# A change to a kernel

A Trainium2 kernel in raw Bass. Each change is traced through the code before it is run; then its result is given, and at the end why.

## The inputs

From the reference program:

~~~python
D_MODEL = 1024
BATCH = 1
SEQ = 256
DEPTH = 2
N_A_LAYERS = DEPTH // 2
N_B_LAYERS = DEPTH - N_A_LAYERS
N_META = 16
EPS = 1e-6
NEG_INF = -1e30
D_FF = 2816
GLA_HEADS = 4
GLA_DK = D_MODEL // 2 // GLA_HEADS
GLA_DV = D_MODEL // GLA_HEADS
GLA_QK = GLA_HEADS * GLA_DK
GLA_V = GLA_HEADS * GLA_DV
GLA_RANK = 16
GLA_TAU = 16.0
GLA_IN = 2 * GLA_QK + 2 * GLA_V + GLA_RANK
CHUNK = 64
N_Q_HEADS = 16
N_KV_HEADS = 4
HEAD_DIM = 64
GROUP = N_Q_HEADS // N_KV_HEADS
WINDOW = 128
ROT_DIM = HEAD_DIM // 4
ROPE_THETA = 500000.0
DEPTH_2 = 1
HG_HEADS = 4
HG_DK = 128
HG_DV = 128
HG_KEY_WIDTH = HG_HEADS * HG_DK
HG_WIDTH = HG_HEADS * HG_DV
HG_CHUNK = 64
MB_HEADS = 8
MB_DH = 64
MB_WIDTH = MB_HEADS * MB_DH
MB_BLOCK = 256
MB_TOPK = 3
MB_QCHUNK = 16
REL_BUCKETS = 32
REL_MAX_DIST = 128
N_GROUPS = 4
EXPERTS_PER_GROUP = 8
N_EXPERTS = N_GROUPS * EXPERTS_PER_GROUP
TOP_K = 2
EXPERT_HIDDEN = 512
MOE_BLOCK = 128
DN_ALPHA = (2.0 * DEPTH_2) ** 0.25
DN_BETA = (8.0 * DEPTH_2) ** -0.25
def setup_inputs(seed=0):
    out = dict(first_inputs(seed))
    for name, value in second_inputs(seed + 1).items():
        if name != "x":
            out[name + "_2"] = value
    return out
def setup_inputs(seed=0):
    import zlib
    import numpy as np
    out = dict(_drawn_inputs(seed))
    spreads = {}
    factors = {'gla_norm': 2.706,
     'kv_norm': 3.182,
     'swa_sinks': 8.0,
     'b_in_2': 8.0,
     'lb_logits_2': 7.995,
     'hg_norm_g_2': 3.565,
     'rel_bias_2': 3.22,
     'b_group_2': 38.335,
     'b_expert_2': 24.197,
     'ln2_b_2': 2.809}
    for name, (base, spread) in spreads.items():
        noise = np.random.default_rng([zlib.crc32(name.encode()), seed]).standard_normal(out[name].shape)
        drawn = base * np.exp(spread * noise) if base else spread * noise
        out[name] = __import__('jax').numpy.asarray(drawn.astype(out[name].dtype))
    for name, factor in factors.items():
        out[name] = (out[name] * factor).astype(out[name].dtype)
    return out
~~~

## The kernel

This version passes the check below. Parts that the changes do not touch are left out, as marked.

~~~python
from contextlib import ExitStack
import numpy as np
import concourse.bass as bass
from concourse import mybir
F32 = mybir.dt.float32
F32R = mybir.dt.float32r
I32 = mybir.dt.int32
U32 = mybir.dt.uint32
ALU = mybir.AluOpType
ACT = mybir.ActivationFunctionType
AX = mybir.AxisListType.X
P = 128
D = 1024
KT = D // P
SEQ = 256
META = 16
TA = SEQ + META
FF = 2816
FT = FF // P
EPS = 1e-6
# ... lines 21 to 23 left out
NEG = -1e30
# ... lines 25 to 29 left out
RAW = 2
PARTS = 4
UNIT = 2 * KT * P
OUT_UNIT = FT * P
HALF = OUT_UNIT // 2
# ... lines 35 to 48 left out
def constants():
# ... lines 50 to 54 left out
    part = np.where(d < 8, i + 8, i - 8)
# ... lines 56 to 71 left out
    own = np.where(t <= s, 0, NEG)
# ... lines 73 to 89 left out
class Stream:
    def __init__(self):
        self.n = 0
    def take(self, n):
        first, self.n = self.n, self.n + n
        return first
class Tiles:
    def __init__(self, uses, banks, n):
        self.banks, self.base = banks, {b: uses[b] for b in banks}
        for i in range(n):
            uses[banks[i % len(banks)]] += 1
    def at(self, i, it=0, body=0):
        b = self.banks[i % len(self.banks)]
        return b, self.base[b] + i // len(self.banks) + it * (body // len(self.banks))
def two_blocks(nc, xT, w_units, w_out_units, w_gate_up, w_down, table, levels, params, rows, out):
    ctx = ExitStack()
    with ctx:
        def sb(name, shape, dt=F32):
            return ctx.enter_context(nc.sbuf_tensor(name, shape, dt))
        def sem(name):
            return ctx.enter_context(nc.semaphore(name))
# ... lines 111 to 113 left out
        zg = sb("zg", [P, KT * TA])
        sq = sb("sq", [P, 2, TA])
        acc = sb("acc", [P, TA])
        var = sb("var", [P, TA])
        std = sb("std", [P, TA])
        rs = sb("rs", [P, TA])
        kT = sb("kT", [P, 2, TA])
        vs = sb("vs", [P, 3, 256])
        small = sb("small", [P, 320])
        cst = sb("cst", [P, NC_COLS])
        par = sb("par", [P, NP_COLS])
        halfg = sb("halfg", [P, 96])
# ... lines 126 to 128 left out
        with before_moe as early:
            def eb(name, shape, dt=F32):
                return early.enter_context(nc.sbuf_tensor(name, shape, dt))
            raw = eb("raw", [P, RAW * OUT_UNIT])
            w_hi = eb("w_hi", [P, PARTS * HALF], F32R)
            w_lo = eb("w_lo", [P, PARTS * HALF], F32R)
            with ExitStack() as ffn_only:
                hid_hi = ffn_only.enter_context(nc.sbuf_tensor("hid_hi", [P, FT * TA], F32R))
                hid_lo = ffn_only.enter_context(nc.sbuf_tensor("hid_lo", [P, FT * TA], F32R))
# ... lines 138 to 141 left out
        ps = [ctx.enter_context(nc.psum_tensor(f"ps{b}", [P, 512], F32)) for b in range(8)]
        bias_rows = nc.dram_tensor("bias_rows", [8, P * 384], F32, kind="Internal").ap()
        def C(name, a=0, b=None, parts=slice(0, P)):
            at, n = C_COLS[name]
            return cst[parts, at + a:at + (n if b is None else b)]
# ... lines 147 to 158 left out
        def tile(buf, m, t, w=TA):
            return buf[:, m * w:m * w + t]
# ... lines 161 to 228 left out
        consts_in, params_in, x_in, levels_in, rows_in, ln2_in = (
            sem(n) for n in ("consts_in", "params_in", "x_in", "levels_in", "rows_in", "ln2_in"))
        bias_out, bias_in, out_stored = sem("bias_out"), sem("bias_in"), sem("out_stored")
        full = [sem(f"full{b}") for b in range(8)]
        evac = [sem(f"evac{b}") for b in range(8)]
        landed = [sem(f"landed{s}") for s in range(RAW)]
        hi_made, lo_made, hw_made = sem("hi_made"), sem("lo_made"), sem("hw_made")
        e_landed = [sem(f"e_landed{s}") for s in range(2 * EXP_UNITS)]
        half_begun = sem("half_begun")
        exp_begun = sem("exp_begun")
# ... lines 239 to 244 stand in the diff
        act_chain, dve_chain = sem("act_chain"), sem("dve_chain")
        soft_made, decay_in, decay_made = (sem(n) for n in ("soft_made", "decay_in", "decay_made"))
        q_roped, neg_max, exp_made, p_ready = (sem(n) for n in ("q_roped", "neg_max", "exp_made", "p_ready"))
        lb_in, lb_exp = sem("lb_in"), sem("lb_exp")
        hg_arg, hg_ln, lvl_in, lvl_exp, lvl_ready = (
            sem(n) for n in ("hg_arg", "hg_ln", "lvl_in", "lvl_exp", "lvl_ready"))
        ln_in, centred, ln_squared, x2_ready = (sem(n) for n in ("ln_in", "centred", "ln_squared", "x2_ready"))
        route_in, route_exp, m_ready, table_ready = (
            sem(n) for n in ("route_in", "route_exp", "m_ready", "table_ready"))
        p_made, pw_made, pw_turned, parts_made, moved = (
            sem(n) for n in ("p_made", "pw_made", "pw_turned", "parts_made", "moved"))
        y_zeroed, silu_made, y_done = (sem(n) for n in ("y_zeroed", "silu_made", "y_done"))
        fin_centred, fin_squared, fin_var, fin_std, out_ready = (
# ... lines 258 to 263 stand in the diff
            plan[f"out{n}"] = (units.take(KT), Tiles(uses, MAIN, KT))
        def tiles(name, banks, n):
            plan[name] = Tiles(uses, banks, n)
        tiles("stat0", [7], 1)
        tiles("bias", [4, 5, 6], 8)
# ... lines 269 to 282 left out
        plan["gout"] = (units.take(4), Tiles(uses, MAIN, 8))
        tiles("stat3", [7], 1)
        tiles("stat4", [7], 1)
        ffn_plan(1)
        tiles("stat5", [7], 1)
        tiles("stat6", [7], 1)
        plan["ks"] = (units.take(1), Tiles(uses, MAIN, 2))
        tiles("krot", [4, 5], 2)
        plan["vs"] = (units.take(1), Tiles(uses, MAIN, 3))
        ffn_plan(2)
        tiles("stat7", [7], 1)
        tiles("stat8", [7], 1)
        plan["sq"] = (units.take(4), Tiles(uses, MAIN, 8))
        tiles("qrot", [4, 5], 8)
        tiles("ss", MAIN, 32)
# ... lines 298 to 324 left out
        N_UNITS = units.n
# ... lines 326 to 330 left out
        for key, val in plan.items():
# ... lines 332 to 334 left out
            first = val[0]
# ... lines 336 to 347 left out
        for kind, _, first, n in runs:
            for u in range(first, first + n):
                is_out[u] = bool(kind)
        def half_size(u):
            return HALF if is_out[u] else UNIT // 2
        def raw_slot(u, a, n):
            return raw[:, (u % RAW) * OUT_UNIT + a:(u % RAW) * OUT_UNIT + a + n]
        def part(w, c, a, n):
            return w[:, (c % PARTS) * HALF + a:(c % PARTS) * HALF + a + n]
        @block.sync
        def _(sp):
            sp.dma_start(h[:, :], xT).then_inc(x_in, 16)
            sp.dma_start(par[:, :], params).then_inc(params_in, 16)
            def load(kind, row, u, it=0):
                n = OUT_UNIT if kind else UNIT
                src = (w_out_units if kind else w_units)[bass.ds(row + RAW * it, 1), :, :]
# ... lines 364 to 366 left out
            for kind, row, first, n in runs:
# ... lines 368 to 372 left out
                row, first, n = row + head, first + head, n - head
# ... lines 374 to 378 left out
            def load_expert(e, slot, wait=None):
                for i in range(EXP_UNITS):
                    if wait is not None:
                        sp.wait_ge(exp_begun, wait + i)
                    if i < 4:
                        src = w_gate_up[bass.ds(e, 1), 2 * P * i:2 * P * (i + 1), :]
                    else:
                        src = w_down[bass.ds(e, 1), 2 * P * (i - 4):2 * P * (i - 3), :]
                    at = slot * EXP_UNITS + i
                    sp.dma_start(ring[:, at * UNIT:(at + 1) * UNIT].rearrange("p (k n) -> p k n", k=2),
                                 src.rearrange("a (k p) n -> p (a k) n", p=P)).then_inc(e_landed[at], 16)
# ... lines 390 to 400 left out
        def _(pool):
            for i in (5, 6, 7):
                pool.wait_ge(evac[plan["bias"].at(i)[0]], plan["bias"].at(i)[1] + 1)
# ... lines 404 to 409 left out
            for i in range(8):
                src = bias_rows[i, 127:127 + P * 383].rearrange("(p n) -> p n", p=P)[:, 0:SEQ]
                pool.dma_start(b_bias[:, i * SEQ:(i + 1) * SEQ], src).then_inc(bias_in, 16)
# ... lines 413 to 419 left out
        def _(pe):
            def mm(out_ap, lhsT, rhs, start, stop):
                return nc.tensor.matmul(out_ap, lhsT, rhs, start=start, stop=stop, skip_group_check=True)
# ... lines 423 to 425 left out
            def free(t):
                if not isinstance(t[1], int) or t[1] > 0:
                    pe.wait_ge(evac[t[0]], t[1])
                return ps[t[0]]
            def taken(t):
                pe.wait_ge(evac[t[0]], t[1] + 1)
            def arrive(u, j, it=0):
                c = 2 * u + j
                pe.wait_ge(lo_made, c + 1 + 2 * RAW * it)
                return c
            def three(out_ap, hi, lo, moving_hi, moving_lo, start, stop):
# ... lines 437 to 443 stand in the diff
                        c = arrive(u, j // (n_tiles // 2), it)
                    bank = free(t)
                    for k in range(kt):
                        a = (j % (n_tiles // 2) * kt + k) * P
                        x = slice((at + k) * TA, (at + k) * TA + w)
                        if x_base is not None and j == 0:
                            pe.wait_ge(x_ready, x_base + k + 1)
                        first, m = three(bank[:, 0:w], part(w_hi, c, a, P), part(w_lo, c, a, P),
                                         src[0][:, x], src[1][:, x], k == 0, k == kt - 1)
# ... lines 453 to 459 stand in the diff
                    for k in range(KT):
                        if k % 4 == 0:
                            c = arrive(u, k // 4)
                        x = slice(k * TA + a, k * TA + a + n)
                        first, m = three(bank[0:n, 0:256], src[0][:, x], src[1][:, x],
                                         part(w_hi, c, k % 4 * 256, 256), part(w_lo, c, k % 4 * 256, 256),
                                         k == 0, k == KT - 1)
# ... lines 467 to 513 stand in the diff
                stat(0, TA)
                for i in range(8):
                    t = plan["bias"].at(i)
                    bank = free(t)
# ... lines 518 to 534 stand in the diff
                bank = free(t)
                mm(bank[:, 0:TA], W("w_gate", i * GDK, (i + 1) * GDK, slice(0, RANK)), g_lr[0:RANK, :],
                   True, True).then_inc(full[t[0]], 1)
# ... lines 538 to 554 left out
            for i in range(GH):
# ... lines 556 to 559 left out
                turn(bank[0:META, 256:384], g_kw[:, i * TA + SEQ:(i + 1) * TA]).then_inc(full[t[0]], 1)
# ... lines 561 to 587 left out
            for i in range(GH):
                taken(plan["o"].at(2 * i + 1))
                t = plan["gst"].at(i)
                bank = free(t)
                mm(bank[:, 0:TA], C("ones"), tile(g_sq, 2 * i, TA), True, False)
# ... lines 593 to 614 stand in the diff
                    taken(plan["sq"][1].at(i))
                    t = plan["qrot"].at(i)
# ... lines 617 to 626 stand in the diff
                S, TT, V = (plan[x] for x in names)
                def scores(g):
                    done(g)
# ... lines 630 to 650 left out
                for g in range(groups):
                    if g + 1 < groups:
                        scores(g + 1)
                    for u in range(4):
# ... lines 655 to 657 left out
                        pe.wait_ge(p_ready, first + 4 * g + u + 1)
# ... lines 659 to 668 left out
            attend(("ss", "sT", "sv"), 8, 0, a_p, TA, a_pT,
                   lambda g, hs, n: s_q[hs, g * SEQ + n * P:g * SEQ + (n + 1) * P],
                   lambda g, hs, key, size: kT[hs, g // 4, key:key + size],
                   lambda g, b, key, size: vs[0:size, key // P, (2 * (g // 4) + b) * 64:(2 * (g // 4) + b) * 64 + 64],
                   lambda n: swa_segs[n],
# ... lines 674 to 683 stand in the diff
                if LEVELS[n]:
                    pe.wait_ge(lvl_ready, n + 1)
                for p in range(2):
# ... lines 687 to 730 left out
            for i in range(4):
# ... lines 732 to 734 left out
                mm(bank[:, 0:SEQ], C("ones"), b_sq[:, i * SEQ:(i + 1) * SEQ], True, True).then_inc(full[t[0]], 1)
# ... lines 736 to 859 left out
        def _(act):
            chain, ahead = [0], [0]
            def did(ins):
                ins.then_inc(act_chain, 1)
                chain[0] += 1
            def own():
                act.wait_ge(act_chain, chain[0])
# ... lines 867 to 887 stand in the diff
            def operands(n, w, gain_of, also=None):
                for m in range(KT):
                    if n:
                        act.wait_ge(h_ready, 8 * (n // 2 - 1) + m + 1)
                    if also is not None:
                        high(m, tile(h, m, w), w, hid_hi, scale=also(m))
# ... lines 894 to 899 stand in the diff
            def root(t, src, dst):
                act.wait_ge(evac[t[0]], t[1] + 1)
# ... lines 902 to 921 stand in the diff
                    tg = T.at(2 * j, it, 4)
                    act.wait_ge(evac[tg[0]], tg[1] + 1)
                    nc.scalar.activation(tile(sg, j, w), tile(sg, j, w), ACT.Silu).then_inc(gate_silu, 1)
                with act.Fori(0, FT // 2 - 1) as it:
# ... lines 926 to 937 stand in the diff
            split_to(plan["in0"][0] + 1)
            act.wait_ge(lb_in, 2)
            nc.scalar.activation(small[:, 0:8], small[:, 0:8], ACT.Exp).then_inc(lb_exp, 1)
# ... lines 941 to 961 left out
            nc.scalar.activation(g_e2, g_e1, ACT.Ln, bias=C("ones", 0, 1)).then_inc(soft_made, 1)
            act.wait_ge(decay_in, 1)
            nc.scalar.activation(g_e0, g_b, ACT.Exp, scale=1.0 / 16).then_inc(decay_made, 1)
            nc.scalar.activation(g_e1, g_b, ACT.Exp, scale=-1.0 / 16).then_inc(decay_made, 1)
            act.wait_ge(decay_in, 2)
            nc.scalar.activation(g_e2, g_e2, ACT.Exp, scale=1.0 / 16).then_inc(decay_made, 1)
# ... lines 968 to 1054 left out
            for i in range(4):
# ... lines 1056 to 1059 left out
                nc.scalar.activation(b_kf[:, i * SEQ:(i + 1) * SEQ], bank[:, 0:SEQ], ACT.Sigmoid, scale=-1.0,
                                     bias=small[:, 12 + i:13 + i]).then_inc(evac[t[0]], 1)
# ... lines 1062 to 1079 left out
            for i in range(4):
# ... lines 1081 to 1083 left out
                nc.scalar.activation(b_a[:, i * SEQ:(i + 1) * SEQ], bank[:, 0:SEQ], ACT.Copy).then_inc(evac[t[0]], 1)
# ... lines 1085 to 1088 left out
            h3 = h[:, :].rearrange("p (m t) -> p m t", m=KT)[:, :, 0:SEQ]
            z3 = zg[:, :].rearrange("p (m t) -> p m t", m=KT)[:, :, 0:SEQ]
            act.wait_ge(centred, 1)
            nc.scalar.activation(z3, h3, ACT.Square).then_inc(ln_squared, 1)
            root(plan["lnvar"].at(0), var[:, 0:SEQ], std[:, 0:SEQ])
            for i in range(4):
                t = plan["xtok"].at(i)
                nc.scalar.activation(m_x[:, (i // 2) * D + (i % 2) * 512:(i // 2) * D + (i % 2) * 512 + 512],
                                     filled(t)[:, :], ACT.Copy).then_inc(evac[t[0]], 1)
# ... lines 1098 to 1104 left out
            nc.scalar.activation(m_xT, filled(t)[:, :], ACT.Copy).then_inc(evac[4], 1)
            with act.Fori(0, n_pairs) as pair:
                for s in range(2):
# ... lines 1108 to 1110 left out
                    nc.scalar.activation(m_sg, ps[5][:, 0:256], ACT.Silu).then_inc(silu_made, 1)
                    act.wait_ge(full[6], E_BASE[6] + b + 1)
                    nc.scalar.activation(m_hT, ps[6][:, 0:256], ACT.Copy).then_inc(ht_made, 1)
                    nc.scalar.activation(m_pT, ps[6][:, 256:512], ACT.Copy).then_inc(evac[6], 1)
                    act.wait_ge(full[4], E_BASE[4] + b + 1)
                    nc.scalar.activation(m_xT, ps[4][:, :], ACT.Copy).then_inc(evac[4], 1)
# ... lines 1117 to 1121 left out
            nc.scalar.activation(small[:, 104:106], small[:, 102:104], ACT.Sqrt).then_inc(fin_std, 1)
            for p in range(2):
                act.wait_ge(out_ready, p + 1)
                act.dma_start(out[0, p * P:(p + 1) * P, :], m_o[:, p * D:(p + 1) * D]).then_inc(out_stored, 16)
# ... lines 1126 to 1132 stand in the diff
                chain[0] += 1
                return chain[0]
            def own(c=None):
                dve.wait_ge(dve_chain, chain[0] if c is None else c)
            def then(ins):
                did(ins)
                own()
            def filled(t):
                dve.wait_ge(full[t[0]], t[1] + 1)
# ... lines 1142 to 1157 stand in the diff
            def to_x(m, src, w):
                dst = tile(x_hi, m, w), tile(x_lo, m, w)
                then(v.tensor_copy(dst[0], src))
                low_part(dst, src).then_inc(x_ready, 1)
            def add_square(n, m, w):
                q = 8 * (n // 2) + m
                dve.wait_ge(sq_made, q + 1)
# ... lines 1165 to 1171 stand in the diff
                v.tensor_scalar(mid, bank[:, 0:w], 1.0 / mean_of, eps, ALU.mult, ALU.add).then_inc(evac[t[0]], 1)
                stds[0] += 1
# ... lines 1174 to 1180 stand in the diff
                src = tile(h, m, w) if src is None else src
                hi = tile(dst[0], m, w).bitcast(F32)
                if factor is None:
                    e = v.tensor_tensor(tile(dst[1], m, w), src, hi, ALU.subtract)
                else:
                    e = v.scalar_tensor_tensor(tile(dst[1], m, w), src, factor, hi, ALU.mult, ALU.subtract)
                e.then_inc(x_ready, 1)
# ... lines 1188 to 1221 stand in the diff
                    tg, tu = T.at(2 * j, it, 4), T.at(2 * j + 1, it, 4)
                    at = it * (2 * TA) + j * TA
                    cols = slice(at, at + w) if isinstance(it, int) else bass.ds(at, w)
                    g, x = tile(sg, j, w), tile(hw, j, w)
                    dve.wait_ge(full[tg[0]], tg[1] + 1)
                    v.tensor_tensor(g, ps[tg[0]][:, 0:w], rs[:, 0:w], ALU.mult).then_inc(evac[tg[0]], 1)
                    dve.wait_ge(full[tu[0]], tu[1] + 1)
                    v.tensor_tensor(x, ps[tu[0]][:, 0:w], rs[:, 0:w], ALU.mult).then_inc(evac[tu[0]], 1)
                    mine(tu)
                    dve.wait_ge(gate_silu, FT * n + 2 * it + j + 1)
                    v.tensor_tensor(hid_hi[:, cols], x, g, ALU.mult)
# ... lines 1233 to 1246 stand in the diff
            did(v.tensor_tensor(small[:, 0:4], l0, small[:, 8:12], ALU.subtract))
            v.tensor_tensor(small[:, 4:8], l1, small[:, 8:12], ALU.subtract).then_inc(lb_in, 1)
            v.tensor_scalar(halfg[:, :], W("gains"), 0.5, None, ALU.mult).then_inc(lb_in, 1)
# ... lines 1250 to 1256 stand in the diff
            sum_squares(TA)
            split_to(plan["in0"][0] + 1)
            inverse_rms(0, TA)
# ... lines 1260 to 1271 left out
            for i in range(8):
                t = plan["r"][1].at(i)
                split_to(plan["r"][0] + i // 2 + 1)
                v.tensor_tensor(tile(g_r, i, TA), filled(t)[:, 0:TA], rs[:, :], ALU.mult).then_inc(evac[t[0]], 1)
                if i == 1:
# ... lines 1277 to 1282 stand in the diff
                        v.tensor_scalar(tile(g_b, n, TA), filled(t)[:, 0:TA], W("b_gate", n, n + 1), None, ALU.add)\
                            .then_inc(evac[t[0]], 1)
            mine(plan["gate"].at(3))
# ... lines 1286 to 1298 left out
            v.tensor_tensor(e4[:, :, SEQ:TA], b4[:, :, TA - 1:TA].to_broadcast([P, GH, META]), b4[:, :, SEQ:TA],
                            ALU.subtract).then_inc(decay_in, 1)
# ... lines 1301 to 1359 left out
            for i in range(GH):
                r = tile(g_kw, i, TA)
                stds[0] += 1
                dve.wait_ge(std_made, stds[0])
# ... lines 1364 to 1381 left out
            for i in range(2):
                t = plan["ks"][1].at(i)
                v.tensor_tensor(tile(s_kraw, i, TA), filled(t)[:, 0:TA], rs[:, :], ALU.mult).then_inc(evac[t[0]], 1)
            split_to(plan["in2"][0])
            for i in range(2):
                t = plan["krot"].at(i)
                bank = filled(t)
                v.tensor_tensor(tile(s_krot, i, TA), bank[:, 0:TA], C("sin"), ALU.mult).then_inc(evac[t[0]], 1)
# ... lines 1390 to 1399 left out
            def rotate(i):
# ... lines 1401 to 1406 left out
                v.tensor_tensor(x, bank[:, 0:SEQ], C("sin", 0, SEQ), ALU.mult).then_inc(evac[t[0]], 1)
# ... lines 1408 to 1410 left out
            for j in range(4):
                split_to(plan["sq"][0] + j + 1)
                for i in (2 * j, 2 * j + 1):
# ... lines 1414 to 1419 stand in the diff
            rotate(6)
            rotate(7)
            def attend(names, groups, first, pb, pitch, widths, mask_of, sinks, between=None):
# ... lines 1423 to 1444 left out
                for g in range(groups):
# ... lines 1446 to 1448 left out
                    dve.wait_ge(exp_made, first + g + 1)
# ... lines 1450 to 1469 left out
            for i in range(8):
                last = v.tensor_tensor(b_bias[:, i * SEQ:(i + 1) * SEQ], b_bias[:, i * SEQ:(i + 1) * SEQ], C("ninf"), ALU.add)
# ... lines 1472 to 1497 left out
            for n in range(8):
# ... lines 1499 to 1504 left out
                if n < 7:
                    last = v.tensor_tensor(d3[:, :, 1, :], b3[:, :, 1, :], ref, ALU.subtract)
                else:
                    last = v.tensor_copy(d3[:, :, 1, :], b3[:, :, 1, :])
# ... lines 1509 to 1578 left out
            h3 = h[:, :].rearrange("p (m t) -> p m t", m=KT)[:, :, 0:SEQ]
# ... lines 1580 to 1823 left out
~~~

## The check

Each version is built for the chip and then run in the instruction-level simulator with its race detector on. The run must end, and the outputs must be finite and agree with the reference within bounds. A version can fail by a data race, a semaphore race, a deadlock, NaN or inf, wrong values, a read of memory that it has not written, or a refusal by the build. The simulator fills memory that was never written with NaN and refuses most reads of bytes that still belong to an earlier tile.

## Change 1, to the kernel above

~~~diff
--- before.py
+++ after.py
@@ -239,6 +239,7 @@
         ht_made, w_taken, yhi_made = sem("ht_made"), sem("w_taken"), sem("yhi_made")
         sq_made, sq_used, std_made = sem("sq_made"), sem("sq_used"), sem("std_made")
         squared, sums_made = sem("squared"), sem("sums_made")
+        eps_set, eps_made, turned_back = sem("eps_set"), sem("eps_made"), sem("turned_back")
         xhi_made, scaled = sem("xhi_made"), sem("scaled")
         gate_silu, hid_made = sem("gate_silu"), sem("hid_made")
         x_ready, h_ready = sem("x_ready"), sem("h_ready")
@@ -258,6 +259,7 @@
             sem(n) for n in ("fin_centred", "fin_squared", "fin_var", "fin_std", "out_ready"))
         units, uses = Stream(), [0] * 8
         MAIN = [0, 1, 2, 3]
+        G_INDEX = {0: 0, 1: 2, 2: 3, 3: 5}
         plan = {}
         def ffn_plan(n):
             plan[f"in{n}"] = (units.take(FT), Tiles(uses, MAIN, 2 * FT))
@@ -437,7 +439,24 @@
                 first = mm(out_ap, hi, moving_hi, start, False)
                 mm(out_ap, hi, moving_lo, False, False)
                 return first, mm(out_ap, lo, moving_hi, False, stop)
-            def project(u, T, i, src, w, it=0, body=0, kt=KT, n_tiles=2, at=0, x_base=None):
+            def project_as_made(u, T, i, src, w, x_base):
+                ts = [T.at(i), T.at(i + 1)]
+                cs = [arrive(u, j) for j in range(2)]
+                banks = [free(t) for t in ts]
+                for k in range(KT):
+                    x = slice(k * TA, k * TA + w)
+                    pe.wait_ge(x_ready, x_base + k + 1)
+                    for j in range(2):
+                        first, m = three(banks[j][:, 0:w], part(w_hi, cs[j], k * P, P), part(w_lo, cs[j], k * P, P),
+                                         src[0][:, x], src[1][:, x], k == 0, k == KT - 1)
+                        if (k, j) in ((0, 0), (KT - 1, 1)):
+                            first.then_inc(half_begun, 1)
+                        if k == KT - 1:
+                            m.then_inc(full[ts[j][0]], 1)
+            def project(u, T, i, src, w, it=0, body=0, kt=KT, n_tiles=2, at=0, x_base=None, between=None):
+                if x_base is not None and n_tiles == 2:
+                    project_as_made(u, T, i, src, w, x_base)
+                    return
                 for j in range(n_tiles):
                     t = T.at(i + j, it, body)
                     if j % (n_tiles // 2) == 0:
@@ -453,7 +472,9 @@
                         if j % (n_tiles // 2) == 0 and k == 0:
                             first.then_inc(half_begun, 1)
                     m.then_inc(full[t[0]], 1)
-            def project_tokens(u, T, i, src, spans):
+                    if j == 0 and between is not None:
+                        between()
+            def project_tokens(u, T, i, src, spans, between=None):
                 for j, (a, n) in enumerate(spans):
                     t = T.at(i + j)
                     bank = free(t)
@@ -467,47 +488,58 @@
                         if (j, k) in ((0, 0), (len(spans) - 1, 4)):
                             first.then_inc(half_begun, 1)
                     m.then_inc(full[t[0]], 1)
+                    if j == 0 and between is not None:
+                        between()
+            def stat_begin(n, w):
+                t = plan[f"stat{n}"].at(0)
+                bank = free(t)
+                pe.wait_ge(sq_used, 7 * (n // 2 + 1))
+                mm(bank[:, 0:w], C("ones"), acc[:, 0:w], True, False)
+            def stat_end(n, w):
+                t = plan[f"stat{n}"].at(0)
+                pe.wait_ge(sq_made, 8 * (n // 2 + 1))
+                mm(ps[t[0]][:, 0:w], C("ones"), sq[:, 1, 0:w], False, True).then_inc(full[t[0]], 1)
             def stat(n, w, columns=False):
                 t = plan[f"stat{n}"].at(0)
-                if n % 2:
-                    pe.wait_ge(sq_used, 8 * (n // 2 + 1))
-                else:
-                    pe.wait_ge(sums_made, n // 2 + 1)
+                pe.wait_ge(sums_made, n // 2 + 1)
                 bank = free(t)
-                m = mm(bank[:, 0:w], C("ones"), acc[:, 0:w], True, True)
+                for i in range(2):
+                    m = mm(bank[:, 0:w], C("ones"), tile(zg, i, w), i == 0, i == 1)
                 if columns:
                     for s, (a, size) in enumerate(((0, P), (P, P), (SEQ, META))):
-                        m = mm(bank[0:size, 300 + s:301 + s], acc[:, a:a + size], C("ones", 0, 1), True, True)
+                        for i in range(2):
+                            m = mm(bank[0:size, 300 + s:301 + s], zg[:, i * TA + a:i * TA + a + size],
+                                   C("ones", 0, 1), i == 0, i == 1)
                 m.then_inc(full[t[0]], 1)
             X, HID = (x_hi, x_lo), (hid_hi, hid_lo)
             def ffn(n, x_base, w, between=None):
                 u0, T = plan[f"in{n}"]
                 project(u0, T, 0, X, w, x_base=x_base)
-                if between is not None:
-                    between()
-                project(u0 + 1, T, 2, X, w)
+                project(u0 + 1, T, 2, X, w, between=between)
                 with pe.Fori(1, FT // RAW) as it:
                     for j in range(RAW):
                         project(u0 + j, T, 2 * j, X, w, it, 2 * RAW)
                 u1, T = plan[f"out{n}"]
-                with pe.Fori(0, KT // 4) as it2:
-                    for j in range(4):
-                        t = T.at(j, it2, 4)
-                        bank = free(t)
-                        if j == 0:
-                            pe.wait_ge(hid_made, FT * (n + 1) - 1)
-                        for k in range(FT):
-                            if j == 0 and k == FT - 1:
-                                pe.wait_ge(hid_made, FT * (n + 1))
-                            if k % (FT // 2) == 0:
-                                c = arrive(u1 + j, k // (FT // 2), 2 * it2)
-                            a = k % (FT // 2) * P
-                            x = slice(k * TA, k * TA + w)
-                            first, m = three(bank[:, 0:w], part(w_hi, c, a, P), part(w_lo, c, a, P),
-                                             hid_hi[:, x], hid_lo[:, x], k == 0, k == FT - 1)
-                            if k % (FT // 2) == 0:
-                                first.then_inc(half_begun, 1)
-                        m.then_inc(full[t[0]], 1)
+                for j in range(KT):
+                    t = T.at(j)
+                    bank = free(t)
+                    if j == 0:
+                        pe.wait_ge(hid_made, FT * (n + 1) - 1)
+                    for k in range(FT):
+                        if j == 0 and k == FT - 1:
+                            pe.wait_ge(hid_made, FT * (n + 1))
+                        if j == KT - 1 and k == FT // 2 - 1:
+                            stat_begin(2 * G_INDEX[n] + 1, w)
+                        if k % (FT // 2) == 0:
+                            c = arrive(u1 + j, k // (FT // 2))
+                        a = k % (FT // 2) * P
+                        x = slice(k * TA, k * TA + w)
+                        first, m = three(bank[:, 0:w], part(w_hi, c, a, P), part(w_lo, c, a, P),
+                                         hid_hi[:, x], hid_lo[:, x], k == 0, k == FT - 1)
+                        if k % (FT // 2) == 0:
+                            first.then_inc(half_begun, 1)
+                    m.then_inc(full[t[0]], 1)
+                stat_end(2 * G_INDEX[n] + 1, w)
             def first_stat():
                 pe.wait_ge(consts_in, 16)
                 pe.wait_ge(params_in, 16)
@@ -518,17 +550,15 @@
                     mm(bank[:, 0:384], W("rel_bias", i, i + 1, slice(0, 32)).to_broadcast([32, P]),
                        C("onehot", 0, 384, slice(0, 32)), True, True).then_inc(full[t[0]], 1)
             ffn(0, 0, TA, first_stat)
-            stat(1, TA)
             u0, T = plan["r"]
             project(u0, T, 0, X, TA, x_base=8)
-            stat(2, TA, True)
             t = plan["lr"].at(0)
             bank = free(t)
             for k in range(KT):
                 m = mm(bank[0:RANK, 0:TA], W("w_lr", k * RANK, (k + 1) * RANK), h[:, k * TA:(k + 1) * TA],
                        k == 0, k == KT - 1)
             m.then_inc(full[t[0]], 1)
-            project(u0 + 1, T, 2, X, TA)
+            project(u0 + 1, T, 2, X, TA, between=lambda: stat(2, TA, True))
             taken(plan["lr"].at(0))
             for i in range(GH):
                 t = plan["gate"].at(i)
@@ -593,22 +623,20 @@
                 mm(bank[:, 0:TA], C("ones"), tile(g_sq, 2 * i + 1, TA), False, True).then_inc(full[t[0]], 1)
             u0, T = plan["gout"]
             for j in range(4):
-                project(u0 + j, T, 2 * j, X, TA, x_base=None if j else 16)
-            stat(3, TA)
+                project(u0 + j, T, 2 * j, X, TA, x_base=None if j else 16,
+                        between=(lambda: stat_begin(3, TA)) if j == 3 else None)
+            stat_end(3, TA)
             ffn(1, 24, TA, lambda: stat(4, TA))
-            stat(5, TA)
             u0, T = plan["ks"]
             project(u0, T, 0, HID, TA, x_base=32)
-            stat(6, TA, True)
             u0, T = plan["vs"]
-            project_tokens(u0, T, 0, HID, ((0, P), (P, P), (SEQ, META)))
+            project_tokens(u0, T, 0, HID, ((0, P), (P, P), (SEQ, META)), lambda: stat(6, TA, True))
             for i in range(2):
                 taken(plan["ks"][1].at(i))
                 t = plan["krot"].at(i)
                 bank = free(t)
                 mm(bank[:, 0:TA], C("rot"), tile(s_kraw, i, TA), True, True).then_inc(full[t[0]], 1)
             ffn(2, 40, SEQ)
-            stat(7, SEQ)
             u0, T = plan["sq"]
             def rotate(j):
                 for i in (2 * j, 2 * j + 1):
@@ -617,10 +645,9 @@
                     bank = free(t)
                     mm(bank[:, 0:SEQ], C("rot"), s_q[:, i * SEQ:(i + 1) * SEQ], True, True).then_inc(full[t[0]], 1)
             for j in range(4):
-                project(u0 + j, T, 2 * j, X, SEQ, x_base=None if j else 48)
-                if j == 0:
-                    stat(8, SEQ)
-                else:
+                project(u0 + j, T, 2 * j, X, SEQ, x_base=None if j else 48,
+                        between=(lambda: stat(8, SEQ)) if j == 1 else None)
+                if j:
                     rotate(j - 1)
             rotate(3)
             def attend(names, groups, first, pb, pitch, pT, q_of, k_of, v_of, segs, done, lag=0):
@@ -674,10 +701,10 @@
                    lambda g: pe.wait_ge(q_roped, g + 1), lag=1)
             u0, T = plan["sout"]
             for j in range(4):
-                project(u0 + j, T, 2 * j, X, SEQ, x_base=None if j else 56)
-            stat(9, SEQ)
+                project(u0 + j, T, 2 * j, X, SEQ, x_base=None if j else 56,
+                        between=(lambda: stat_begin(9, SEQ)) if j == 3 else None)
+            stat_end(9, SEQ)
             ffn(3, 64, SEQ, lambda: stat(10, SEQ))
-            stat(11, SEQ)
             def level(n):
                 if n == 0:
                     taken(plan["hq"][1].at(3))
@@ -867,21 +894,23 @@
             def filled(t):
                 act.wait_ge(full[t[0]], t[1] + 1)
                 return ps[t[0]]
+            def split_half(u, j, it=0, filled_since=False):
+                n = half_size(u)
+                c = 2 * u + j
+                act.wait_ge(landed[u % RAW], 16 * (u // RAW + 1) + 16 * it)
+                if (not isinstance(it, int) or c >= PARTS) and not filled_since:
+                    act.wait_ge(half_begun, c - PARTS + 2 + 2 * RAW * it)
+                nc.scalar.activation(part(w_hi, c, 0, n), raw_slot(u, j * n, n), ACT.Copy).then_inc(hi_made, 1)
             def split(u, it=0):
-                n = half_size(u)
-                act.wait_ge(landed[u % RAW], 16 * (u // RAW + 1) + 16 * it)
-                for j in range(2):
-                    c = 2 * u + j
-                    if not isinstance(it, int) or c >= PARTS:
-                        act.wait_ge(half_begun, c - PARTS + 2 + 2 * RAW * it)
-                    nc.scalar.activation(part(w_hi, c, 0, n), raw_slot(u, j * n, n), ACT.Copy).then_inc(hi_made, 1)
-            def split_to(u):
-                while ahead[0] <= min(u, N_UNITS - 1):
-                    split(ahead[0])
+                split_half(u, 0, it)
+                split_half(u, 1, it)
+            def split_to(u, halves=2):
+                while ahead[0] < min(2 * u + halves, 2 * N_UNITS):
+                    split_half(ahead[0] // 2, ahead[0] % 2)
                     ahead[0] += 1
             def square(q, src, w):
-                if q >= 2:
-                    act.wait_ge(sq_used, q - 1)
+                if q % 8 >= 2:
+                    act.wait_ge(sq_used, 7 * (q // 8) + q % 8 - 1)
                 nc.scalar.activation(sq[:, q % 2, 0:w], src, ACT.Square).then_inc(sq_made, 1)
             def high(m, src, w, dst=x_hi, **scale):
                 nc.scalar.activation(tile(dst, m, w), src, ACT.Copy, **scale).then_inc(xhi_made, 1)
@@ -894,6 +923,9 @@
                     else:
                         high(m, tile(h, m, w), w, scale=gain_of(m))
                     nc.scalar.activation(tile(zg, m, w), tile(h, m, w), ACT.Square).then_inc(squared, 1)
+                if n:
+                    nc.scalar.activation(sq[:, 0, 0:w], var[:, 0:w], ACT.Square,
+                                         scale=float((EPS * D / P) ** 0.5)).then_inc(eps_made, 1)
                 if also is not None:
                     for m in range(KT):
                         high(m, tile(h, m, w), w, scale=gain_of(m))
@@ -902,20 +934,34 @@
                 nc.scalar.activation(dst, src, ACT.Sqrt).then_inc(std_made, 1)
             def root_stat(n, w, columns=False):
                 t = plan[f"stat{n}"].at(0)
+                bank = filled(t)
+                if n == 0:
+                    act.wait_ge(eps_set, 1)
                 if columns:
-                    act.wait_ge(evac[t[0]], t[1] + 1)
-                    nc.scalar.activation(small[:, 252:255], small[:, 248:251], ACT.Sqrt)
-                root(t, var[:, 0:w], std[:, 0:w])
+                    nc.scalar.activation(small[:, 252:254], bank[:, 300:302], ACT.Sqrt, scale=1.0 / D)
+                    nc.scalar.activation(small[0:META, 254:255], bank[0:META, 302:303], ACT.Sqrt, scale=1.0 / D)
+                if n % 2 or n == 0:
+                    nc.scalar.activation((var if n else std)[:, 0:w], bank[:, 0:w], ACT.Sqrt, bias=small[:, 264:265],
+                                         scale=1.0 / D).then_inc(evac[t[0]], 1)
+                else:
+                    nc.scalar.activation(std[:, 0:w], bank[:, 0:w], ACT.Sqrt, scale=1.0 / D).then_inc(evac[t[0]], 1)
             def branch_out(name, n, g, table, w, per=2):
                 u0, T = plan[name]
+                nc.scalar.preload_act_table(ACT.Sqrt)
                 for m in range(KT):
                     split_to(u0 + m // per + 1)
+                    if m == KT - 1:
+                        split_to(u0 + m // per + 2, 1)
                     t = T.at(m)
                     bank = filled(t)
                     square(8 * (n // 2) + m, bank[:, 0:w], w)
                     nc.scalar.activation(tile(zg, m, w), bank[:, 0:w], ACT.Copy,
                                          scale=gain(g, m, table)).then_inc(evac[t[0]], 1)
                 root_stat(n, w)
+                u = u0 + (KT - 1) // per + 2
+                if u < N_UNITS:
+                    split_half(u, 1, filled_since=True)
+                    ahead[0] += 1
             def ffn(n, g, w):
                 u0, T = plan[f"in{n}"]
                 def gate(j, it):
@@ -926,12 +972,11 @@
                     for j in range(2):
                         gate(j, it)
                         split(u0 + j + 2, it)
-                ahead[0] = u0 + FT
+                ahead[0] = 2 * (u0 + FT)
                 for j in range(2):
                     gate(j, FT // 2 - 1)
                     split_to(u0 + FT + j)
-                branch_out(f"out{n}", 2 * g_index[n] + 1, g, halfg, w, 1)
-            g_index = {0: 0, 1: 2, 2: 3, 3: 5}
+                branch_out(f"out{n}", 2 * G_INDEX[n] + 1, g, halfg, w, 1)
             act.wait_ge(params_in, 16)
             act.wait_ge(x_in, 16)
             operands(0, TA, lambda m: gain(0, m))
@@ -1126,7 +1171,7 @@
             act.wait_ge(out_stored, 32)
         @block.vector
         def _(dve):
-            chain, ahead, stds, highs, sums = [0], [0], [0], [0], [0]
+            chain, ahead, stds, highs, sums, turns = [0], [0], [0], [0], [0], [0]
             v = nc.vector
             def did(ins):
                 ins.then_inc(dve_chain, 1)
@@ -1142,16 +1187,18 @@
                 return ps[t[0]]
             def mine(t):
                 dve.wait_ge(evac[t[0]], t[1] + 1)
+            def split_half(u, j, it=0):
+                n = half_size(u)
+                c = 2 * u + j
+                dve.wait_ge(hi_made, c + 1 + 2 * RAW * it)
+                v.tensor_tensor(part(w_lo, c, 0, n), raw_slot(u, j * n, n), part(w_hi, c, 0, n).bitcast(F32),
+                                ALU.subtract).then_inc(lo_made, 1)
             def split(u, it=0):
-                n = half_size(u)
-                for j in range(2):
-                    c = 2 * u + j
-                    dve.wait_ge(hi_made, c + 1 + 2 * RAW * it)
-                    v.tensor_tensor(part(w_lo, c, 0, n), raw_slot(u, j * n, n), part(w_hi, c, 0, n).bitcast(F32),
-                                    ALU.subtract).then_inc(lo_made, 1)
-            def split_to(u):
-                while ahead[0] <= min(u, N_UNITS - 1):
-                    split(ahead[0])
+                split_half(u, 0, it)
+                split_half(u, 1, it)
+            def split_to(u, halves=2):
+                while ahead[0] < min(2 * u + halves, 2 * N_UNITS):
+                    split_half(ahead[0] // 2, ahead[0] % 2)
                     ahead[0] += 1
             def low_part(dst, src):
                 return v.tensor_tensor(dst[1], src, dst[0].bitcast(F32), ALU.subtract)
@@ -1165,7 +1212,7 @@
                 if m == 0:
                     v.tensor_copy(acc[:, 0:w], sq[:, q % 2, 0:w]).then_inc(sq_used, 1)
                 else:
-                    dve.wait_ge(sq_used, q)
+                    dve.wait_ge(sq_used, 7 * (n // 2) + m)
                     v.tensor_tensor(acc[:, 0:w], acc[:, 0:w], sq[:, q % 2, 0:w], ALU.add).then_inc(sq_used, 1)
             def inverse_root(t, w, mean_of, eps, mid, root, dst):
                 bank = filled(t)
@@ -1174,7 +1221,15 @@
                 dve.wait_ge(std_made, stds[0])
                 then(v.reciprocal(dst, root))
             def inverse_rms(n, w):
-                inverse_root(plan[f"stat{n}"].at(0), w, D, EPS, var[:, 0:w], std[:, 0:w], rs[:, 0:w])
+                mine(plan[f"stat{n}"].at(0))
+                then(v.reciprocal(rs[:, 0:w], (var if n % 2 else std)[:, 0:w]))
+            def turn_back(w):
+                own()
+                then(v.reciprocal(acc[:, 0:w], var[:, 0:w]))
+                h3 = h[:, :].rearrange("p (m t) -> p m t", m=KT)[:, :, 0:w]
+                q = acc[:, 0:w].rearrange("p (a t) -> p a t", a=1).to_broadcast([P, KT, w])
+                v.tensor_tensor(h3, h3, q, ALU.mult).then_inc(turned_back, 1)
+                turns[0] += 1
             def low(m, w, factor=None, dst=(x_hi, x_lo), src=None):
                 highs[0] += 1
                 dve.wait_ge(xhi_made, highs[0])
@@ -1188,34 +1243,45 @@
             def sum_squares(w):
                 sums[0] += 1
                 dve.wait_ge(squared, 8 * sums[0])
-                squares = zg[:, :].rearrange("p (m t) -> p t m", m=KT)[:, 0:w, :]
-                v.tensor_reduce(acc[:, 0:w], squares, AX, ALU.add).then_inc(sums_made, 1)
+                z4 = zg[:, :].rearrange("p (m t) -> p m t", m=KT)
+                then(v.tensor_tensor(z4[:, 0:4, 0:w], z4[:, 0:4, 0:w], z4[:, 4:8, 0:w], ALU.add))
+                last = v.tensor_tensor(z4[:, 0:2, 0:w], z4[:, 0:2, 0:w], z4[:, 2:4, 0:w], ALU.add)
+                if sums[0] > 1:
+                    then(last)
+                    dve.wait_ge(eps_made, sums[0] - 1)
+                    last = v.tensor_tensor(tile(zg, 0, w), tile(zg, 0, w), sq[:, 0, 0:w], ALU.add)
+                last.then_inc(sums_made, 1)
             def inverse_rms_columns(n, w):
-                t = plan[f"stat{n}"].at(0)
-                bank = filled(t)
-                v.tensor_scalar(small[:, 248:250], bank[:, 300:302], 1.0 / D, EPS, ALU.mult, ALU.add)
-                v.tensor_scalar(small[0:META, 250:251], bank[0:META, 302:303], 1.0 / D, EPS, ALU.mult, ALU.add)
                 inverse_rms(n, w)
                 then(v.reciprocal(small[:, 256:259], small[:, 252:255]))
             def residual(name, n, w, factor_of=None, dst=(x_hi, x_lo), per=2):
                 u0, T = plan[name]
                 for m in range(KT):
                     split_to(u0 + m // per + 1)
-                    add_square(n, m, w)
-                inverse_rms(n, w)
+                    if m < KT - 1:
+                        add_square(n, m, w)
+                split_to(u0 + (KT - 1) // per + 2, 1)
+                if n == 11:
+                    inverse_rms(n, w)
+                else:
+                    mine(plan[f"stat{n}"].at(0))
                 for m in range(KT):
                     mine(T.at(m))
                 steps = []
                 for m in range(KT + 2):
                     if m < KT:
-                        z = tile(zg, m, w)
-                        steps.append(did(v.tensor_tensor(z, z, rs[:, 0:w], ALU.mult)))
+                        if n == 11:
+                            e = v.tensor_tensor(tile(zg, m, w), tile(zg, m, w), rs[:, 0:w], ALU.mult)
+                        else:
+                            e = v.tensor_tensor(tile(h, m, w), tile(h, m, w), var[:, 0:w], ALU.mult)
+                        steps.append(did(e))
                     if 1 <= m <= KT:
                         own(steps[m - 1])
                         v.tensor_tensor(tile(h, m - 1, w), tile(h, m - 1, w), tile(zg, m - 1, w), ALU.add)\
                             .then_inc(h_ready, 1)
                     if m >= 2:
                         low(m - 2, w, factor_of and factor_of(m - 2), dst)
+                split_to(u0 + (KT - 1) // per + 2)
             def ffn_in(n, w):
                 u0, T = plan[f"in{n}"]
                 def hidden(j, it):
@@ -1233,14 +1299,21 @@
                     v.tensor_tensor(x, x, g, ALU.mult).then_inc(hw_made, 1)
                     dve.wait_ge(hw_made, FT * n + 2 * it + j + 1)
                     low_part((hid_hi[:, cols], hid_lo[:, cols]), x).then_inc(hid_made, 1)
-                with dve.Fori(0, FT // 2 - 1) as it:
+                for j in range(2):
+                    hidden(j, 0)
+                    split(u0 + j + 2)
+                if n:
+                    turn_back(w)
+                with dve.Fori(1, FT // 2 - 1) as it:
                     for j in range(2):
                         hidden(j, it)
                         split(u0 + j + 2, it)
-                ahead[0] = u0 + FT
+                ahead[0] = 2 * (u0 + FT)
                 for j in range(2):
                     hidden(j, FT // 2 - 1)
                     split_to(u0 + FT + j)
+            did(v.memset(small[:, 252:255], 1.0))
+            v.memset(small[:, 264:265], EPS).then_inc(eps_set, 1)
             dve.wait_ge(params_in, 16)
             l0, l1 = W("lb_logits", 0, 4), W("lb_logits", 4, 8)
             then(v.tensor_tensor(small[:, 8:12], l0, l1, ALU.max))
@@ -1250,7 +1323,6 @@
             then(v.tensor_scalar(small[:, 12:16], W("b_in", 4, 8), -1.0, None, ALU.mult))
             lr3, gn3 = (x.rearrange("p (k n) -> p k n", k=KT) for x in (W("w_lr"), W("gains", 2 * KT, 3 * KT)))
             did(v.tensor_tensor(lr3, lr3, gn3.to_broadcast([P, KT, RANK]), ALU.mult))
-            did(v.memset(small[:, 248:251], 1.0))
             dve.wait_ge(x_in, 16)
             for m in range(KT):
                 low(m, TA, gain(0, m))
@@ -1277,6 +1349,8 @@
                     t = plan["lr"].at(0)
                     v.tensor_tensor(g_lr[0:RANK, :], filled(t)[0:RANK, 0:TA], rs[0:RANK, :], ALU.mult)\
                         .then_inc(evac[t[0]], 1)
+                if i == 2:
+                    turn_back(TA)
                 if i == 3:
                     for n in range(GH):
                         t = plan["gate"].at(n)
@@ -1414,6 +1488,8 @@
                     t = plan["sq"][1].at(i)
                     v.tensor_tensor(s_q[:, i * SEQ:(i + 1) * SEQ], filled(t)[:, 0:SEQ], rs[:, 0:SEQ], ALU.mult)\
                         .then_inc(evac[t[0]], 1)
+                if j == 1:
+                    turn_back(SEQ)
                 if j:
                     rotate(2 * j - 2)
                     rotate(2 * j - 1)
~~~

### Trace

1. The hunks in order.
 - Three semaphores are added: `eps_set`, `eps_made`, `turned_back`. `G_INDEX` moves up.
 - PE gains `project_as_made` (two banks at once), a `between` hook after the first tile, and `stat_begin`/`stat_end` on bank 7. Even `stat` reads two `zg` tiles.
 - The FFN-out loop is unrolled with `stat_begin` at j=7, k=10.
 - Call sites: stats 2, 6, 8 move into hooks; odd stats are split in two.
 - ACT: half-wise splitting, `square` waits of 7 per branch, the eps square into `sq[:, 0]`, and `root_stat` reading PSUM and incrementing `evac`.
 - DVE: matching splits, `turn_back`, the halving adds in `zg`, `h*var + z`, and memsets of `small` 252:255 and 264.

2. Does the rescaled residual keep its value? The new h is `h*var + zg`, with var = sqrt(ms+eps); `turn_back` multiplies by 1/var. The next norm needs eps·var². `Square` with scale (EPS·D/P)^0.5 gives var²·EPS·D/P on each of 128 partitions. The ones-matmul sums to var²·EPS·D, and `scale=1.0 / D` yields EPS·var². The algebra holds; n=11 keeps `rs` from `var`.

3. `sq_used` now rises 7 per branch. For q%8=2 the wait is base+1, so m=0 has been added; for q%8=7 it is base+6, so m=5 has been added and `sq[:, 1]` is free. `stat_begin` waits for 7·(n//2+1), and `stat_end` waits for `sq_made` 8·(n//2+1). For n=3 these are 14 and 16, and the counts agree.

4. Can `stat_begin` block the work that feeds it? In gout, j=3, the hook follows tile 6, whose `full` has been incremented. ACT before tile 6 splits unit u0+4, the last half waiting for `half_begun` 2u0+7. Tile 6's first matmul brings it to 2(u0+3)+1 = 2u0+7. ACT squares tile 6, DVE adds it, and PE goes on to tile 7. In FFN-out at j=7, k=10 only tile 6 is needed, and its split waits for 2u0+13, the start of unit u0+6. Neither stalls.

5. Is the missing `half_begun` wait in `filled_since=True` a hazard? The gout half is c=2u0+11, overwriting c=2u0+7, which is tile 7. ACT has passed `filled(t)` for tile 7 by then. MATMULs start and complete in program order, as the Trainium skill's TensorE page states, so the slot's reads are over.

6. Nobody waits on `turned_back`. Its write of `h` follows `squared`, `xhi_made` and, for the GLA, the full count of `lr` at i=1, so other engines' reads have ended. On DVE, for the calls in `ffn_in`, the later `hw_made` waits in `hidden` are on instructions issued after it in a strict FIFO queue, before the residual reads `h`. In the SWA branch the lines after `rotate` are partly left out.

7. Now the moved stats against banks. `Tiles.at(i)` gives `self.banks[i % len(self.banks)]`, so every plan over MAIN starts at bank 0.
 - Stat 2: r tiles 0, 1, then lr, then r tile 2, then the hook. r tile 2 is bank 2, last used by out0, which ACT evacuates without `rs(2)`. The bank of `lr` is in a left-out line.
 - Stat 0, 4, 10: the hook follows in-tile 2, bank 2; the previous users again need nothing from this stat.
 - Stat 8: the hook at j=1 follows tile 2, bank 2. That is free too, since only tiles 0 and 1 await `rs`.
 - Stat 6: the hook is in `project_tokens` for vs, a different plan, so its first tile needs its own check.

8. `plan["ks"] = (units.take(1), Tiles(uses, MAIN, 2))` takes banks 0 and 1. With U earlier uses of bank 0, ks tile 0 is (0, U) and `uses[0]` becomes U+1; krot uses banks 4 and 5. `plan["vs"] = (units.take(1), Tiles(uses, MAIN, 3))` has base[0]=U+1, so vs tile 0 is (0, U+1). On PE, `bank = free(t)` in `project_tokens` issues `pe.wait_ge(evac[t[0]], t[1])`, that is evac[0] ≥ U+1. That value is reached only once ks tile 0 has been evacuated.

9. Who evacuates ks tile 0? DVE: `v.tensor_tensor(tile(s_kraw, i, TA), filled(t)[:, 0:TA], rs[:, :], ALU.mult).then_inc(evac[t[0]], 1)`. It needs `rs` of stat 6. The call of `inverse_rms_columns(6, ...)` is in left-out, unchanged lines, but it must stand before this multiply, or the passing kernel would have scaled K by the previous norm. Its first act now is `mine(plan["stat6"].at(0))`, a wait on evac[7].

10. Who increments that? ACT's `root_stat(6, TA, True)`, after `filled(t)` on bank 7. `full[7]` comes from PE's `stat(6, TA, True)`, now run by `if j == 0 and between is not None: between()`, after vs tile 0's matmuls. Those lie behind `free`. The cycle is: PE waits for evac[0]=U+1, DVE waits for evac[7], ACT waits for full[7], and PE has yet to issue stat 6. Before the change, stat 6 came directly after the ks projection, which broke the cycle.

11. Could another increment lift evac[0] to U+1? Every tile increments once, and all U earlier ones are counted in the threshold; the next is ks tile 0 itself. The stall is independent of timing. `project_as_made` for ks only takes banks 0 and 1 and does not run stat 6.

12. Remaining places: the columns groups in bank 7 are opened and completed one after another, so `start` clears nothing still accumulating. `small[:, 264:265]` is written by the memset before `eps_set`, which ACT awaits at n=0; other users of that column are not visible. `sq[:, 0]` is rewritten after `h_ready`, later than the last add. None of these precedes the cycle with a certain fault.

13. The first certain fault is the three-engine cycle at the vs projection, met on every schedule; everything earlier closes on the printed lines, apart from lr's unseen bank, which would also show as a hang. The forecast is a deadlock.

Verdict before the run: it deadlocks (chance of passing: 4 in 100).

### Result

The version deadlocked.

~~~text
DeadlockException: Deadlock detected!
simulate(): machine quiescent with 10 timeline(s) still parked — deadlock:
  Core 0: ACT waits for PE, PE waits for ACT.
  The program has branches, so an instruction said to be still to come may never run.
  Core 0: ACT is stuck at I-8650 (Activation, kernel.py:941): full7 (Sem116) is 10 and must be >= 11. PE I-3373 (Matmult, kernel.py:424) would add 1, but comes 33 instructions after I-3338, where PE is stuck; 26 more instructions would add to it.
  Core 0: PE is stuck at I-3338 (EventSemaphore, just before kernel.py:424): evac0 (Sem117) is 40 and must be >= 41. ACT I-8661 (Activation, kernel.py:1044) would add 1, but comes 8 instructions after I-8650, where ACT is stuck; 46 more instructions would add to it.
  Core 0: DVE is stuck at I-10612 (Reciprocal, kernel.py:1225): evac7 (Sem124) is 10 and must be >= 11. ACT I-8652 (Activation, kernel.py:947) would add 1, but comes 2 instructions after I-8650, where ACT is stuck; 26 more instructions would add to it.
  Core 0: PL is stuck at I-505 (DMACopy, kernel.py:414): full7 (Sem116) is 10 and must be >= 24. PE I-3373 (Matmult, kernel.py:424) would add 1, but comes 33 instructions after
~~~

## Trying a fix

Steps 8 to 10 found this cycle: PE's evac0 41 is vs tile 0's `free`, ACT's full7 11 is the columns `Sqrt` of stat 6, and DVE's evac7 11 is `inverse_rms(6)`. The repair must issue stat 6 before that `free`; no other printed hook reuses an unscaled bank.

~~~diff
--- before.py
+++ after.py
@@ -631,5 +631,6 @@
             project(u0, T, 0, HID, TA, x_base=32)
             u0, T = plan["vs"]
-            project_tokens(u0, T, 0, HID, ((0, P), (P, P), (SEQ, META)), lambda: stat(6, TA, True))
+            stat(6, TA, True)
+            project_tokens(u0, T, 0, HID, ((0, P), (P, P), (SEQ, META)))
             for i in range(2):
                 taken(plan["ks"][1].at(i))
~~~

ACT and DVE already stand at the consumers of stat 6, so `squared`, `eps_made` and `sums_made` do not depend on the vs projection. With stat 6 ahead of vs tile 0, bank 7 fills, `rs` is made and ks tile 0 is evacuated. No count changes. The remaining risk is a fault in the later stages, hidden so far: `turn_back` in the query branch, stat 8's hook, or a left-out call that passes `x_base` into `project_as_made`. Chance of passing: 84 in 100.

The patched version passed the check.

The run confirms that the ring is gone and that the later stages named in the forecast pass in the simulator; the patched version was not run on a chip. The patch cures the fault but gives up running stat 6 behind vs tile 0. "The repair must issue stat 6 before that `free`" is too strong: banks 2 and 3, last used by `out1`, are emptied without stat 6, so the `vs` bank list is another place.

## Why change 1 failed

The rule, from the code: a wait placed before an instruction must not need that instruction's result. What protected these lines before the change was the order on PE: `stat(6, TA, True)` stood ahead of `project_tokens`, so the wait for bank 0 came after it. A chip would hang too (not run): the Trainium skill's debugging page lists unsatisfiable semaphore waits as a cause of hangs.

The trace in hindsight. The forecast of the trace was right, and steps 8 to 10 decided it. Step 9 rested on the left-out place of `inverse_rms_columns(6, ...)`; DVE stuck at the Reciprocal supports it. For evac0 the message names an ACT increment on a line that is not printed; by the printed code the one that the wait needs is DVE's multiply of `ks` tile 0, which comes after that Reciprocal. Step 7 left the bank of `lr` open; the patched version changes only the place of stat 6, so that doubt closes in the simulator. The same pass covers the unseen users of `small[:, 264:265]` in step 12 and the partly unseen SWA lines in step 6, in the simulator only.

To carry over. When an instruction is moved behind other work on its engine, check each wait that now stands before it: none may need, through any chain of engines, the result being delayed. Here the wait was for a bank whose previous user could be emptied only with the delayed statistic.
